# Moving most of the remaining query-projection quarters into the scheduled first phase, with a new modulation split, load order and attention-phase pumping

A Trainium2 kernel in Tile, reviewed for correctness before it was run.

## The reference

~~~python
import math
import jax, jax.numpy as jnp
from jax import lax
import numpy as np
D_MODEL = 2048
BATCH = 1
SEQ = 256
DEPTH = 1
N_MIXERS = 2
ATTN_HEAD_DIM = 64
ATTN_Q_HEADS = D_MODEL // ATTN_HEAD_DIM
ATTN_KV_HEADS = 8
ATTN_GROUP = ATTN_Q_HEADS // ATTN_KV_HEADS
WINDOW = 128
ATTN_BLOCK = 128
ROPE_THETA = 10000.0
ATTN_QKV_W = (ATTN_Q_HEADS + 2 * ATTN_KV_HEADS) * ATTN_HEAD_DIM
MLSTM_HEADS = 4
MLSTM_DV = D_MODEL // MLSTM_HEADS
MLSTM_DK = MLSTM_DV // 2
MLSTM_CHUNK = 64
MLSTM_QK_W = MLSTM_HEADS * MLSTM_DK
MLSTM_V_W = MLSTM_HEADS * MLSTM_DV
MLSTM_IN_W = 2 * MLSTM_QK_W + 2 * MLSTM_V_W + 4 * MLSTM_HEADS
D_FF = 4 * D_MODEL
DEEPNORM_ALPHA = (2.0 * DEPTH) ** 0.25
DEEPNORM_BETA = (8.0 * DEPTH) ** -0.25
LN_EPS = 1e-5
HEAD_NORM_EPS = 1e-6
kernel_name = 'hybrid_swa_sink_mlstm_deepnorm_adaln'
def layer_norm(x, g, b):
    xf = x.astype(jnp.float32)
    mu = jnp.mean(xf, axis=-1, keepdims=True)
    var = jnp.mean(jnp.square(xf - mu), axis=-1, keepdims=True)
    y = (xf - mu) * lax.rsqrt(var + LN_EPS)
    return (y * g.astype(jnp.float32) + b.astype(jnp.float32)).astype(x.dtype)
def rope_cos_sin(positions):
    inv_freq = 1.0 / (ROPE_THETA ** (jnp.arange(0, ATTN_HEAD_DIM, 2, dtype=jnp.float32) / ATTN_HEAD_DIM))
    ang = positions.astype(jnp.float32)[..., None] * inv_freq
    ang = jnp.concatenate([ang, ang], axis=-1)
    return jnp.cos(ang), jnp.sin(ang)
def apply_rope(t, cos, sin):
    t1, t2 = jnp.split(t, 2, axis=-1)
    rot = jnp.concatenate([-t2, t1], axis=-1)
    return (t * cos + rot * sin).astype(t.dtype)
def windowed_gqa_sink(h, positions, w_qkv, b_qkv, sink, w_o, b_o):
    B, S, _ = h.shape
    nb = S // ATTN_BLOCK
    proj = h @ w_qkv + b_qkv
    q, k, v = jnp.split(proj, [ATTN_Q_HEADS * ATTN_HEAD_DIM,
                               (ATTN_Q_HEADS + ATTN_KV_HEADS) * ATTN_HEAD_DIM], axis=-1)
    q = q.reshape(B, S, ATTN_KV_HEADS, ATTN_GROUP, ATTN_HEAD_DIM)
    k = k.reshape(B, S, ATTN_KV_HEADS, ATTN_HEAD_DIM)
    v = v.reshape(B, S, ATTN_KV_HEADS, ATTN_HEAD_DIM)
    cos, sin = rope_cos_sin(positions)
    q = apply_rope(q, cos[:, :, None, None, :], sin[:, :, None, None, :])
    k = apply_rope(k, cos[:, :, None, :], sin[:, :, None, :])
    qb = q.reshape(B, nb, ATTN_BLOCK, ATTN_KV_HEADS, ATTN_GROUP, ATTN_HEAD_DIM)
    pad = ((0, 0), (ATTN_BLOCK, ATTN_BLOCK), (0, 0), (0, 0))
    kp = jnp.pad(k, pad).reshape(B, nb + 2, ATTN_BLOCK, ATTN_KV_HEADS, ATTN_HEAD_DIM)
    vp = jnp.pad(v, pad).reshape(B, nb + 2, ATTN_BLOCK, ATTN_KV_HEADS, ATTN_HEAD_DIM)
    kw = jnp.concatenate([kp[:, :-2], kp[:, 1:-1], kp[:, 2:]], axis=2)
    vw = jnp.concatenate([vp[:, :-2], vp[:, 1:-1], vp[:, 2:]], axis=2)
    s = jnp.einsum('bnqhgd,bnkhd->bnhgqk', qb, kw).astype(jnp.float32) * (ATTN_HEAD_DIM ** -0.5)
    blk = jnp.arange(nb)[:, None, None] * ATTN_BLOCK
    qpos = blk + jnp.arange(ATTN_BLOCK)[None, :, None]
    kpos = blk - ATTN_BLOCK + jnp.arange(3 * ATTN_BLOCK)[None, None, :]
    valid = (jnp.abs(kpos - qpos) <= WINDOW) & (kpos >= 0) & (kpos < S)
    s = jnp.where(valid[None, :, None, None], s, -jnp.inf)
    sk = sink.astype(jnp.float32).reshape(1, 1, ATTN_KV_HEADS, ATTN_GROUP, 1, 1)
    m = jnp.maximum(jnp.max(s, axis=-1, keepdims=True), sk)
    p = jnp.exp(s - m)
    p = p / (jnp.sum(p, axis=-1, keepdims=True) + jnp.exp(sk - m))
    o = jnp.einsum('bnhgqk,bnkhd->bnqhgd', p.astype(vw.dtype), vw)
    o = o.reshape(B, S, ATTN_Q_HEADS * ATTN_HEAD_DIM)
    return o @ w_o + b_o
def mlstm_chunkwise(q, k, v, log_i, log_f):
    Z, S, H, _ = q.shape
    L = MLSTM_CHUNK
    nc = S // L
    def to_chunks(t):
        t = t.reshape((Z, nc, L) + t.shape[2:])
        return jnp.moveaxis(jnp.swapaxes(t, 2, 3), 1, 0)
    qc, kc, vc = to_chunks(q), to_chunks(k), to_chunks(v)
    lic, lfc = to_chunks(log_i), to_chunks(log_f)
    tril = jnp.tril(jnp.ones((L, L), dtype=bool))
    def body(carry, inp):
        C, n, m = carry
        qq, kk, vv, li, lf = inp
        g = jnp.cumsum(lf, axis=-1)
        G = g[..., -1]
        a = g + m[..., None]
        Dm = g[..., :, None] - g[..., None, :] + li[..., None, :]
        Dm = jnp.where(tril, Dm, -jnp.inf)
        m_t = jnp.maximum(a, jnp.max(Dm, axis=-1))
        ea = jnp.exp(a - m_t)
        sc = jnp.einsum('zhtd,zhsd->zhts', qq, kk) * jnp.exp(Dm - m_t[..., None])
        num = ea[..., None] * jnp.einsum('zhtd,zhdv->zhtv', qq, C) + jnp.einsum('zhts,zhsv->zhtv', sc, vv)
        den = ea * jnp.einsum('zhtd,zhd->zht', qq, n) + jnp.sum(sc, axis=-1)
        hh = num / jnp.maximum(jnp.abs(den), jnp.exp(-m_t))[..., None]
        w_log = G[..., None] - g + li
        m_new = jnp.maximum(G + m, jnp.max(w_log, axis=-1))
        decay = jnp.exp(G + m - m_new)
        w = jnp.exp(w_log - m_new[..., None])
        C_new = decay[..., None, None] * C + jnp.einsum('zhs,zhsd,zhsv->zhdv', w, kk, vv)
        n_new = decay[..., None] * n + jnp.einsum('zhs,zhsd->zhd', w, kk)
        return (C_new, n_new, m_new), hh
    init = (jnp.zeros((Z, H, MLSTM_DK, MLSTM_DV), jnp.float32),
            jnp.zeros((Z, H, MLSTM_DK), jnp.float32),
            jnp.full((Z, H), -1e30, jnp.float32))
    _, hs = lax.scan(body, init, (qc, kc, vc, lic, lfc))
    hs = jnp.swapaxes(jnp.moveaxis(hs, 0, 1), 2, 3)
    return hs.reshape(Z, S, H, MLSTM_DV)
def bidir_mlstm(h, w_in, b_in, norm_w, w_o, b_o):
    B, S, _ = h.shape
    proj = h @ w_in + b_in
    q, k, v, o, gates = jnp.split(proj, [MLSTM_QK_W, 2 * MLSTM_QK_W, 2 * MLSTM_QK_W + MLSTM_V_W,
                                         2 * MLSTM_QK_W + 2 * MLSTM_V_W], axis=-1)
    f32 = jnp.float32
    q = q.astype(f32).reshape(B, S, MLSTM_HEADS, MLSTM_DK) * (MLSTM_DK ** -0.5)
    k = k.astype(f32).reshape(B, S, MLSTM_HEADS, MLSTM_DK)
    v = v.astype(f32).reshape(B, S, MLSTM_HEADS, MLSTM_DV)
    gates = gates.astype(f32).reshape(B, S, 4, MLSTM_HEADS)
    both = lambda fw, bw: jnp.concatenate([fw, jnp.flip(bw, axis=1)], axis=0)
    log_i = both(gates[:, :, 0], gates[:, :, 2])
    log_f = jax.nn.log_sigmoid(both(gates[:, :, 1], gates[:, :, 3]))
    hz = mlstm_chunkwise(both(q, q), both(k, k), both(v, v), log_i, log_f)
    hsum = hz[:B] + jnp.flip(hz[B:], axis=1)
    mu = jnp.mean(hsum, axis=-1, keepdims=True)
    var = jnp.mean(jnp.square(hsum - mu), axis=-1, keepdims=True)
    hn = (hsum - mu) * lax.rsqrt(var + HEAD_NORM_EPS)
    hn = hn * norm_w.astype(f32).reshape(MLSTM_HEADS, MLSTM_DV)
    y = jax.nn.sigmoid(o.astype(f32)) * hn.reshape(B, S, MLSTM_V_W)
    return y.astype(h.dtype) @ w_o + b_o
def sq_relu_mlp(h, w1, b1, w2, b2):
    u = jnp.square(jax.nn.relu(h @ w1 + b1))
    return u @ w2 + b2
def setup_inputs(seed: int = 0) -> dict:
    key = jax.random.key(seed)
    ks = jax.random.split(key, 24)
    n_attn = (DEPTH + 1) // N_MIXERS
    n_ml = DEPTH // N_MIXERS
    f32 = jnp.float32
    def w(k, shape, fan_in, gain=1.0):
        return jax.random.normal(k, shape, f32) * (gain * fan_in ** -0.5)
    def small(k, shape, s=0.02):
        return jax.random.normal(k, shape, f32) * s
    x = jax.random.normal(ks[0], (BATCH, SEQ, D_MODEL), f32)
    c = jax.random.normal(ks[1], (BATCH, D_MODEL), f32)
    positions = jnp.broadcast_to(jnp.arange(SEQ, dtype=jnp.int32)[None, :], (BATCH, SEQ))
    attn_w_qkv = w(ks[2], (n_attn, D_MODEL, ATTN_QKV_W), D_MODEL)
    attn_b_qkv = small(ks[3], (n_attn, ATTN_QKV_W))
    attn_sink = jax.random.normal(ks[4], (n_attn, ATTN_Q_HEADS), f32)
    attn_w_o = w(ks[5], (n_attn, ATTN_Q_HEADS * ATTN_HEAD_DIM, D_MODEL), ATTN_Q_HEADS * ATTN_HEAD_DIM, DEEPNORM_BETA)
    attn_b_o = small(ks[6], (n_attn, D_MODEL))
    mlstm_w_in = w(ks[7], (n_ml, D_MODEL, MLSTM_IN_W), D_MODEL)
    f_bias = jnp.linspace(3.0, 6.0, MLSTM_HEADS, dtype=f32)
    gate_bias = jnp.zeros((4, MLSTM_HEADS), f32).at[1].set(f_bias).at[3].set(f_bias)
    base_bias = jnp.concatenate([jnp.zeros((MLSTM_IN_W - 4 * MLSTM_HEADS,), f32), gate_bias.reshape(-1)])
    mlstm_b_in = small(ks[8], (n_ml, MLSTM_IN_W), 0.1) + base_bias
    mlstm_norm_w = 1.0 + small(ks[9], (n_ml, MLSTM_V_W))
    mlstm_w_o = w(ks[10], (n_ml, MLSTM_V_W, D_MODEL), MLSTM_V_W, DEEPNORM_BETA)
    mlstm_b_o = small(ks[11], (n_ml, D_MODEL))
    mod_w = w(ks[12], (DEPTH, D_MODEL, 6 * D_MODEL), D_MODEL, 0.5)
    mod_b = small(ks[13], (DEPTH, 6 * D_MODEL))
    mlp_w1 = w(ks[14], (DEPTH, D_MODEL, D_FF), D_MODEL)
    mlp_b1 = small(ks[15], (DEPTH, D_FF))
    mlp_w2 = w(ks[16], (DEPTH, D_FF, D_MODEL), D_FF, DEEPNORM_BETA)
    mlp_b2 = small(ks[17], (DEPTH, D_MODEL))
    ln_mix_g = 1.0 + small(ks[18], (DEPTH, D_MODEL))
    ln_mix_b = small(ks[19], (DEPTH, D_MODEL))
    ln_mlp_g = 1.0 + small(ks[20], (DEPTH, D_MODEL))
    ln_mlp_b = small(ks[21], (DEPTH, D_MODEL))
    return {'x': x, 'c': c, 'positions': positions,
            'attn_w_qkv': attn_w_qkv, 'attn_b_qkv': attn_b_qkv, 'attn_sink': attn_sink,
            'attn_w_o': attn_w_o, 'attn_b_o': attn_b_o,
            'mlstm_w_in': mlstm_w_in, 'mlstm_b_in': mlstm_b_in, 'mlstm_norm_w': mlstm_norm_w,
            'mlstm_w_o': mlstm_w_o, 'mlstm_b_o': mlstm_b_o,
            'mod_w': mod_w, 'mod_b': mod_b,
            'mlp_w1': mlp_w1, 'mlp_b1': mlp_b1, 'mlp_w2': mlp_w2, 'mlp_b2': mlp_b2,
            'ln_mix_g': ln_mix_g, 'ln_mix_b': ln_mix_b, 'ln_mlp_g': ln_mlp_g, 'ln_mlp_b': ln_mlp_b}
def reference(x, c, positions, attn_w_qkv, attn_b_qkv, attn_sink, attn_w_o, attn_b_o,
              mlstm_w_in, mlstm_b_in, mlstm_norm_w, mlstm_w_o, mlstm_b_o,
              mod_w, mod_b, mlp_w1, mlp_b1, mlp_w2, mlp_b2,
              ln_mix_g, ln_mix_b, ln_mlp_g, ln_mlp_b):
    c_act = jax.nn.silu(c)
    for i in range(DEPTH):
        mod = c_act @ mod_w[i] + mod_b[i]
        sh_m, sc_m, g_m, sh_f, sc_f, g_f = jnp.split(mod, 6, axis=-1)
        hmix = x * (1.0 + sc_m[:, None, :]) + sh_m[:, None, :]
        j = i // N_MIXERS
        if i % N_MIXERS == 0:
            y = windowed_gqa_sink(hmix, positions, attn_w_qkv[j], attn_b_qkv[j], attn_sink[j],
                                  attn_w_o[j], attn_b_o[j])
        else:
            y = bidir_mlstm(hmix, mlstm_w_in[j], mlstm_b_in[j], mlstm_norm_w[j],
                            mlstm_w_o[j], mlstm_b_o[j])
        x = layer_norm(DEEPNORM_ALPHA * x + (1.0 + g_m[:, None, :]) * y, ln_mix_g[i], ln_mix_b[i])
        hff = x * (1.0 + sc_f[:, None, :]) + sh_f[:, None, :]
        y = sq_relu_mlp(hff, mlp_w1[i], mlp_b1[i], mlp_w2[i], mlp_b2[i])
        x = layer_norm(DEEPNORM_ALPHA * x + (1.0 + g_f[:, None, :]) * y, ln_mlp_g[i], ln_mlp_b[i])
    return x
_drawn_inputs = setup_inputs
def setup_inputs(seed=0):
    import zlib
    import numpy as np
    out = dict(_drawn_inputs(seed))
    spreads = {}
    factors = {'attn_b_qkv': 5.293,
     'attn_sink': 8.0,
     'attn_b_o': 3.078,
     'mlp_b1': 4.324,
     'mlp_b2': 19.104,
     'ln_mix_g': 2.722,
     'ln_mix_b': 2.784,
     'ln_mlp_g': 8.314,
     'ln_mlp_b': 7.972}
    for name, (base, spread) in spreads.items():
        noise = np.random.default_rng([zlib.crc32(name.encode()), seed]).standard_normal(out[name].shape)
        drawn = base * np.exp(spread * noise) if base else spread * noise
        out[name] = __import__('jax').numpy.asarray(drawn.astype(out[name].dtype))
    for name, factor in factors.items():
        out[name] = (out[name] * factor).astype(out[name].dtype)
    return out
~~~

## The kernel before

This version passed the check below.

Parts that the change does not touch are left out, as marked.

~~~python
import math
from contextlib import ExitStack
import numpy as np
import concourse.bass as bass
import concourse.tile as tile
from concourse import mybir
from concourse._compat import with_exitstack
from concourse.masks import make_identity
F32 = mybir.dt.float32
F32R = mybir.dt.float32r
I32 = mybir.dt.int32
AF = mybir.ActivationFunctionType
OP = mybir.AluOpType
AX = mybir.AxisListType
PSUM = bass.MemoryType.PSUM
D = 2048
S = 256
NT = S // 128
NK = D // 128
QKV = 3072
FF = 8192
DH = 64
NH = 32
ALPHA = 2.0 ** 0.25
LN_EPS = 1e-5
NEG = -1.0e30
BLK = 4
PRE = 2
OUT_AT = 5
X_AT = 11
SLOT_FILL = (1, 1, 1, 1, 1, 1, 1, 2, 2, 2, 2, 2, 2, 2, 2, 2, 2, 2, 2, 2, 1, 0, 0)
MIXG = (1,) * 16
MIXP = tuple(int(k not in (4, 6, 8, 10, 12, 14)) for k in range(16))
FFG = (4, 4, 4, 4)
FFP = (2, 2, 4, 0)
GMP = 1
CORD = [4, 0, 5, 1, 2, 3]
UNITS = [(k, p) for k in range(NK) for p in range(3)]
RAWS = 5
MORE = 3
NHIGH = 5
NLOW = 5
VECS = 2
def mod_chunks():
    out = []
    for which, sizes, prods in (("m", MIXG, MIXP), ("f", FFG, FFP)):
        k0 = 0
        for nk, p in zip(sizes, prods):
            out += [("w" + which, p, k0, i) for i in range(2 * p)]
            out += [("c" + which, n, k, 0) for k in range(k0 + p, k0 + nk) for n in range(2)]
            k0 += nk
    for which, p in (("m", GMP), ("f", 0)):
        out += [("rg" + which, h, i, 0) for h in range(p) for i in range(8)]
        out += [("cg" + which, 0, k, 0) for k in range(8 * p, NK)]
    return {c: i for i, c in enumerate(out)}
MODS = mod_chunks()
SEQ = [(0, [1, 2]), (1, [3]), (2, []), ((0, 3), [4]), ((0, 4), [5]), (3, [6]), (4, [7]), (5, []), ((1, 3), [8]), ((1, 4), [9]), (6, [10]), (7, [11]), (8, [12]), ((2, 3), [13]), (9, [14]), (10, [15]), (11, [])]
XK = {0: 2, 2: 2, 4: 4, 8: 4, 12: 4}
def first_loads():
    out = [("m", 0, 0), ("m", 0, 1)]
    for n, ks in SEQ:
        out.append(("w", n))
        out += [("m", k, i) for k in ks for i in range(2)]
    return out
def first_order():
    cost = dict(gP=1.1, gD=2.37, r=.27, c=.3, a=.16, H=.55, T=.42, S=.42, h=1.0, l=1.18, u=1.37, e=.6, sp=.85, cp=.6)
    ops = {}
    def op(key, eng, after, rank, kind=None):
        ops[key] = eng, cost[kind or key[0]], after, rank
    for k in range(NK):
        g0, g1 = ("g", k, 0), ("g", k, 1)
        if MIXP[k]:
            op(g0, "PE", [("m", k, 0)], 0, "gP")
            op(g1, "PE", [("m", k, 1), g0], 0, "gP")
            op(("r", k), "ACT", [g1], 0)
            op(("c", k), "PE", [("r", k)], 0)
            op(("a", k), "DVE", [("c", k)], 0)
        else:
            for i, g in enumerate((g0, g1)):
                op(g, "DVE", [("m", k, i), ("cp", 3)], 2, "gD")
            op(("a", k), "DVE", [g0, g1], 0)
        op(("H", k), "ACT", [("a", k)], 0)
        op(("T", k), "DVE", [("a", k)], 1)
        op(("S", k), "DVE", [("H", k), ("T", k)], 0)
    halves, last, freed = [], {"e": [("cp", 3)]}, []
    for n, _ in SEQ:
        q = type(n) is tuple
        for x in range(2):
            h, l = ("h", n, x), ("l", n, x)
            op(h, "ACT", [("w", n)] + [("h",) + v for v in halves[-1:]], 1)
            op(l, "DVE", [h] + [("l",) + v for v in halves[-1:]], 1)
            if len(halves) >= NHIGH:
                ops[h][2].append(freed[len(halves) - NHIGH])
            if len(halves) >= NLOW:
                ops[l][2].append(freed[len(halves) - NLOW])
            halves.append((n, x))
            freed.append(("u", n, 2 + x if q else 2 * x + 1))
        for i in range(4):
            ks = range(4 * n[0], 4 * n[0] + 4) if q else [UNITS[4 * n + i][0]]
            after = [("l", n, i % 2 if q else i // 2)] + [("S", k) for k in ks] + last.get(q, [])
            if q and i % 2 == 0:
                after += last.get("e", [])
            op(("u", n, i), "PE", after, 3)
            last[q] = [("u", n, i)]
            if q and i % 2:
                op(("e", n, i // 2), "DVE" if n[0] else "ACT", [("u", n, i)], 1)
                last["e"] = [("e", n, i // 2)]
    for i in range(4):
        op(("sp", i), "PE", [("cp", i - 1)] if i else [("u", SEQ[0][0], 1)], 4)
        op(("cp", i), "ACT", [("sp", i)], 0)
    loads = first_loads()
    frees = {("g",) + v[1:] if v[0] == "m" else ("l", v[1], 1) for v in loads}
    land, done, engine, slots, out, at = {}, {}, dict(PE=0.0, ACT=0.0, DVE=0.0), [0.0] * (RAWS + MORE), [], 4.6
    ranks = {k: i for i, k in enumerate(ops)}
    while ops:
        while len(land) < len(loads) and slots:
            v = loads[len(land)]
            d = 2.47 * (1 + XK.get(v[1], 0) / 4 * (v[0] == "m" and v[2] == 0 and v[1] > 0))
            at = max(at, slots.pop(0) + 2.6) + d
            land[v] = at + .1
        best = None
        for key, (eng, d, after, rank) in ops.items():
# ... lines 123 to 131 left out
            else:
                if best is None or (round(t, 2), rank, ranks[key]) < best[0]:
                    best = (round(t, 2), rank, ranks[key]), key, t
        _, key, t = best
# ... lines 136 to 142 left out
ORDER_ONLY = mybir.DependencyInfo(mybir.DependencyClass.NoSync, mybir.DependencyReason.DATA)
@with_exitstack
def hybrid_kernel(ctx: ExitStack, tc: tile.TileContext, a, out: bass.AP):
    nc = tc.nc
    cst = ctx.enter_context(tc.tile_pool(name="cst", bufs=1))
    sml = ctx.enter_context(tc.tile_pool(name="sml", bufs=4))
    raws = ctx.enter_context(tc.tile_pool(name="raws", bufs=RAWS))
    whp = ctx.enter_context(tc.tile_pool(name="whp", bufs=NHIGH))
    wlp = ctx.enter_context(tc.tile_pool(name="wlp", bufs=NLOW))
    gen = ctx.enter_context(tc.tile_pool(name="gen", bufs=20))
    psum = ctx.enter_context(tc.tile_pool(name="psum", bufs=8, space=PSUM))
    def bank(name="pa"):
        return psum.tile([128, 512], F32, name=name, tag="bank")
    dram = ctx.enter_context(tc.tile_pool(name="dram", bufs=1, space=bass.MemoryType.DRAM))
    early = ExitStack()
    ctx.push(early.__exit__)
    raws2 = early.enter_context(tc.tile_pool(name="raws2", bufs=MORE))
    more = []
    def g4b(dt=F32):
        if not more:
            early.close()
            more.append(ctx.enter_context(tc.tile_pool(name="gen2", bufs=2 * MORE)))
        return more[0].tile([128, 1024], dt, tag="g4b", name="g4b")
    def g4(dt=F32):
        return gen.tile([128, 1024], dt, tag="g4", name="g4")
    def f32(x):
        return x.bitcast(F32)
    pack = cst.tile([128, 274], F32, name="pack")
# ... lines 171 to 176 left out
    ident = cst.tile([128, 128], F32, name="ident")
# ... lines 178 to 181 left out
    eps = cst.tile([128, 1], F32, name="eps")
    nc.vector.memset(eps, LN_EPS)
    both = cst.tile([128, 2], F32, name="both")
# ... lines 185 to 188 left out
    nsnk = cst.tile([128, NH], F32, name="nsnk")
    nc.vector.tensor_scalar_mul(nsnk, snk, -1.0)
    cact = cst.tile([128, NK], F32, name="cact")
# ... lines 192 to 194 left out
    def masks():
        msk = cst.tile([128, NT, NT * 128], F32, name="msk")
# ... lines 197 to 202 left out
    trig = cst.tile([128, 2, 3, NT, 32], F32, name="trig")
    def rotary_tables():
        tmp = g4()
        posf = cst.tile([128, NT], F32, name="posf")
# ... lines 207 to 253 left out
    cb = cst.tile([128, D], F32, name="cb")
    class Stream:
# ... lines 256 to 272 left out
        def loads(self):
            while len(self.raw) < len(self.q) and self.free:
# ... lines 275 to 277 left out
                r = self.home[-1].tile([128, 2048], F32, name="raw")
                nc.sync.dma_start(r, self.q[len(self.raw)][0])
                self.raw.append(r)
        def freed(self, n):
            if self.deep or self.home[n] is raws:
                self.free.append(self.home[n])
        def pinned(self, i):
            if self.pin:
                tc.keep_in_program_order(i)
        def low(self):
            n = len(self.ls)
            r, kept = self.src[n]
            l = (g4, g4b)[kept - 1](F32R) if kept else wlp.tile([128, 1024], F32R, name="wl")
# ... lines 291 to 294 left out
        def pump(self, vecs, must=0):
            while len(self.ls) < must or self.at < len(self.q):
                self.loads()
                n = len(self.hs)
                if len(self.ls) < n - 1 and len(self.ls) - self.used < self.nl or len(self.ls) < min(must, n):
                    self.low()
                    continue
                if self.at >= len(self.q) or self.at == self.stop:
                    return
                assert self.at < len(self.raw)
                src, use, kept = self.q[self.at]
                if use is not None:
                    if not vecs and n >= must:
                        return
                    vecs = max(vecs - 1, 0)
# ... lines 310 to 312 left out
                    continue
                if n >= must and (n - self.used >= self.nh or kept):
                    return
                if self.at in self.gated:
                    self.gated.pop(self.at)(self.raw[self.at])
                h = (g4, g4b)[kept - 1](F32R) if kept else whp.tile([128, 1024], F32R, name="wh")
# ... lines 319 to 325 left out
        def half(self, at):
            n = len(self.hs)
            h = whp.tile([128, 1024], F32R, name="wh")
# ... lines 329 to 338 left out
        def main(self):
            i = self.im
            self.pump(self.pace, 2 * i + 2)
            self.im += 1
            return self.halves(i)
# ... lines 344 to 348 left out
        def done(self, go=True):
            self.used += 1
            if go:
                self.pump(self.pace)
        def vecs(self, n):
            for _ in range(n):
# ... lines 355 to 361 left out
    S = Stream()
    class Mod:
# ... lines 364 to 374 left out
        def quad(self, lhsT, rhs, stop):
            w = self.w
            for j in range(4):
                i = nc.tensor.matmul(self.ps[32 * j:32 * j + 32, :w], lhsT[j] if type(lhsT) is list else lhsT,
                                     rhs[j], start=self.first, stop=stop)
                if j == 0:
                    S.pinned(i)
                    if S.behind and S.prev is not None:
                        tc.add_manual_dep(i.ins, S.prev.name, ORDER_ONLY, reason="behind")
            self.first = False
        def step(self, raw):
# ... lines 386 to 391 left out
            for k in range(kc):
                kt = i * kc + k
                if self.pairs:
                    if k % 2 == 0:
                        cols = [cact[:, kt + j // 2:kt + j // 2 + 1].to_broadcast([128, 32]) for j in range(4)]
                        self.quad(cols, [r[:, k // 2, j] for j in range(4)], last and k == kc - 2)
                else:
                    self.quad(cact[:, kt:kt + 1].to_broadcast([128, 32]), [r[:, k, j] for j in range(4)],
                              last and k == kc - 1)
            if last and not self.at:
                self.out()
        def out(self):
            self.r = sml.tile([128, 256], F32, name="mrow", bufs=1)
# ... lines 405 to 413 left out
    class Group:
# ... lines 415 to 421 left out
        def set(self, rows, cols):
            self.todo = []
            while rows or cols:
                if rows:
                    self.todo.append(rows.pop(0))
# ... lines 427 to 435 left out
        def columns(self):
            p, k0 = self.p, self.k0
            if p < self.nk:
                d, b = (v[:, :, k0 + p:k0 + self.nk] for v in (self.dst, self.mb))
                nc.vector.tensor_tensor(d, d, b, op=OP.add)
            if not p:
                return
            r = self.m.r
# ... lines 444 to 454 left out
                for n in range(2):
                    d, b = (u[:, n, k0:k0 + 4].rearrange("p (j h) -> p j h", j=2) for u in (self.dst, self.mb))
                    nc.vector.tensor_tensor(d, v[:, 2 * n:2 * n + 2], b, op=OP.add)
                return
            nc.vector.tensor_tensor(self.dst[:, :, k0:k0 + p], v, self.mb[:, :, k0:k0 + p], op=OP.add)
        def turned(self):
            self.pt = self.m.ps[:, 128:130]
            S.pinned(nc.tensor.matmul(self.pt, self.m.r[:, :128], both, start=True, stop=True))
        def added(self):
            k = slice(self.k0, self.k0 + 1)
            d, b = self.dst[:, :, k], self.mb[:, :, k]
            v = self.pt.rearrange("p (n k) -> p n k", n=2) if self.p else d
            S.pinned(nc.vector.tensor_tensor(d, v, b, op=OP.add))
    class Gate(Group):
        def __init__(self, which, p, gb):
            self.row = dram.tile([1, D], F32, name="row" + which)
            rows, cols, self.p, self.gb = [], [], p, gb
            self.ms = []
            for h in range(p):
                m = Mod([MODS["rg" + which, h, i, 0] for i in range(8)], 256)
                m.out = lambda m=m, h=h: self.rows(m, h)
                self.ms.append(m)
                rows += [(m, i) for i in range(8)]
            self.col = cst.tile([128, NK], F32, name="col" + which)
            cols = [(Col(MODS["cg" + which, 0, k, 0], self.col[:, k:k + 1]), 0)
                    for k in range(8 * p, NK)]
            self.set(rows, cols)
        def rows(self, m, h):
            pt = bank("pt")
            r = sml.tile([128, 256], F32, name="mrow", bufs=1)
            nc.scalar.copy(r, m.ps[:, :256])
            for x in range(2):
                nc.tensor.transpose(pt[:, x * 128:x * 128 + 128], r[:, x * 128:x * 128 + 128], ident)
            v = pt[:, :256].rearrange("p (x j q) -> p j x q", x=2, j=4)[:, :, :, 0]
            d = self.col[:, 8 * h:8 * h + 8].rearrange("p (j x) -> p j x", j=4)
            b = self.gb[:, 8 * h:8 * h + 8].rearrange("p (j x) -> p j x", j=4)
            nc.vector.tensor_tensor(d, v, b, op=OP.add)
        def spread(self, g):
            d, b = self.col[:, 8 * self.p:], self.gb[:, 8 * self.p:]
            nc.vector.tensor_tensor(d, d, b, op=OP.add)
            pt = bank("pt")
            nc.tensor.matmul(pt[:NK, :128], self.col, ident, start=True, stop=True)
            r = sml.tile([NK, 128], F32, name="grow", bufs=1)
            nc.scalar.copy(r, pt[:NK, :128])
            nc.gpsimd.dma_start(self.row.rearrange("o (k n) -> (o k) n", k=NK), r)
            for h in range(2):
                nc.gpsimd.dma_start(g[h], self.row[:, h * 1024:h * 1024 + 1024].partition_broadcast(128))
            return lambda c: g[c // 2][:, (c % 2) * 512:(c % 2) * 512 + 512]
    def groups(which, sizes, prods, mb, dst):
        out, k0 = [], 0
        for nk, p in zip(sizes, prods):
            out.append(Group(which, k0, nk, p, mb, dst))
            k0 += nk
        return out
    modm = cst.tile([128, 2, NK], F32, name="modm")
    modf = cst.tile([128, 2, NK], F32, name="modf")
    m_mix = groups("m", MIXG, MIXP, modmb, modm)
    m_ff = groups("f", FFG, FFP, modfb, modf)
    m_gm = Gate("m", GMP, gateb[:, 0])
    m_gf = Gate("f", 0, gateb[:, 1])
    LATE = [(3, 3), (2, 4), (3, 4), (0, 5), (1, 5), (2, 5), (3, 5)]
    wq = lambda g, p: S.plan(a["wqkv"][12 + (p - 3) * 4 + g])
    FIRST = first_loads()
    for v in FIRST:
        if v[0] == "m":
            if v[1] in XK and v[1] and v[2] == 0:
                S.side[len(S.q)] = lambda k=v[1]: load_x(k)
            m_mix[v[1]].plan()
        elif type(v[1]) is tuple:
            wq(*v[1])
        else:
            S.plan(a["wqkv"][v[1]])
    late = [m_gm, m_ff[0], m_ff[1], m_ff[2]]
    lp = [0]
    def plan_late(n):
        for _ in range(n):
            while lp[0] < len(late) and late[lp[0]].planned == late[lp[0]].n:
                lp[0] += 1
            if lp[0] < len(late):
                late[lp[0]].plan()
    OUTS = [(c, j) for j in range(4) for c in range(4)]
    for n in range(-PRE, OUT_AT + 16):
        plan_late(SLOT_FILL[n + PRE])
        if n == X_AT:
            S.side[len(S.q)] = lambda: load_rows()
        if n + PRE < len(LATE):
            wq(*LATE[n + PRE])
        elif n >= OUT_AT:
            S.plan(a["wo"][OUTS[n - OUT_AT]])
    S.stop = len(S.q)
    W1_FILL = [1, 1, 1, 0, 1, 1, 1, 3, 0, 0, 0, 0, 0, 0, 0, 0]
    W1A = [(kg, fq) for p in ((0, 1), (2, 3)) for q in ((0, 1), (2, 3)) for kg in p for fq in q]
    S.plan(a["w1a"][W1A[0]])
    plan_late(4)
    for n, (kg, fq) in enumerate(W1A):
        left = [m.n - m.planned for m in m_ff]
        for _ in range(max(W1_FILL[n], left[2] if n == 6 else 0, left[2] + left[3] if n == 8 else 0)):
            m_ff[2 if m_ff[2].planned < m_ff[2].n else 3].plan()
        if n:
            S.plan(a["w1a"][kg, fq])
    NF = FF // 128 // BLK
    for blk in range(BLK):
        for f in range(NF):
            if blk:
                if blk == 1 and f % 2:
                    if f == 1:
                        first_gf = len(S.q)
                    m_gf.plan()
                S.plan(a["w1b"][(blk - 1) * NF + f])
        for c in range(4):
            for kg in range(4):
                if blk == 1 and kg % 2:
                    m_gf.plan()
                if blk == BLK - 1 and c == 3:
                    S.gated[len(S.q)] = lambda raw: gate(raw, g2(3))
                S.plan(a["w2"][blk, c, kg], None, max(kg - 1, 0) if blk == BLK - 1 and c == 3 else 0)
    acc, xts, held, xs = {}, {}, {}, []
    def part(tiles, t, c):
        return tiles[c][:, t * 512:t * 512 + 512]
    def mm3(ps, xh, xl, wh, wl, start, stop):
        S.pinned(nc.tensor.matmul(ps, xh, wh, start=start, stop=False))
# ... lines 576 to 588 left out
    def part_of(k, x):
        if k // 4 not in held:
            held[k // 4] = g4(F32R), g4(F32R)
        return held[k // 4][x][:, k % 4 * 256:k % 4 * 256 + 256]
    def modulated(x, k):
        sc, sh = modm[:, 0, k:k + 1], modm[:, 1, k:k + 1]
        if x == "H":
            S.pinned(nc.scalar.activation(part_of(k, 0), xts[k], AF.Identity, scale=sc, bias=sh))
        elif x == "T":
            full[k] = sml.tile([128, 512], F32, name="xm", tag="t2", bufs=3)[:, :256]
            S.pinned(nc.vector.tensor_scalar(full[k], xts[k], sc, sh, op0=OP.mult, op1=OP.add))
        else:
            S.pinned(nc.vector.tensor_sub(part_of(k, 1), full.pop(k), f32(part_of(k, 0))))
            xts.pop(k)
    full = {}
    half = {}
    def evict(c, pss):
        new = c not in acc
        if new:
            acc[c] = (g4b if late_tiles else g4)()
        for t in range(NT):
            bq(pss[t], c)
            add_part(pss[t], t, c, new)
    def banks():
        return [bank() for _ in range(NT)]
    sums = [banks() for _ in range(3)]
    gv = bank("gv")
    for k, m in enumerate(m.m for m in m_mix if m.m is not None):
        m.at = lambda k=k: gv[:, k % 2 * 256:k % 2 * 256 + 256]
    def unit(wh, wl, n, i):
        k, p = UNITS[4 * n + i]
        hh, hl = held[k // 4]
        for t in range(NT):
            s = slice(k % 4 * 256 + t * 128, k % 4 * 256 + t * 128 + 128)
            mm3(sums[p][t], hh[:, s], hl[:, s], wh(i), wl(i), k == 0, False)
        if k == NK - 1:
            evict(CORD[p], sums[p])
    quarter_of = {}
    def quarter(wh, wl, g, p, i):
        hh, hl = held[g]
        t = i // 2
        if i % 2 == 0:
            quarter_of[g, p, t] = bank()
        for k in (i % 2 * 2, i % 2 * 2 + 1):
            s = slice(k * 256 + t * 128, k * 256 + t * 128 + 128)
            mm3(quarter_of[g, p, t], hh[:, s], hl[:, s], wh(k), wl(k), k == 0, k == 3)
    def spread(c):
        if c == 0:
            spread_to.append(bank())
        ps = spread_to[0]
        for k in range(4):
            kt = 4 * c + k
            i = nc.tensor.matmul(ps[:, k * 128:k * 128 + 128], cact[:, kt:kt + 1].to_broadcast([128, 128]), ident,
                                 start=True, stop=True)
            if k == 0:
                S.pinned(i)
    spread_to = []
    late_tiles = []
    def add_part(ps, t, c, new):
        d = acc[c][:, t * 512:t * 512 + 512]
        if new:
            S.pinned(nc.scalar.copy(d, ps))
        else:
            S.pinned(nc.vector.tensor_add(d, d, ps))
    BEGIN = [(3, 3), (2, 4), (0, 5)]
    def qkv(g, p):
        hh, hl = held[g]
        wh, wl = S.main()
        c = CORD[p]
        pss = half.pop(c, None) or banks()
        for k2 in (0, 2):
            for t in range(NT):
                for k in (k2, k2 + 1):
                    s = slice(k * 256 + t * 128, k * 256 + t * 128 + 128)
                    mm3(pss[t], hh[:, s], hl[:, s], wh(k), wl(k), k == 0 and (g, p) in BEGIN, False)
            S.done()
            if k2 == 0:
                yield
        if g < 3:
            half[c] = pss
        else:
            evict(c, pss)
    def run(gen, mid=()):
        next(gen)
        for f in mid:
            f()
        for _ in gen:
            pass
    def idle(n):
        ps = bank()
        for _ in range(n):
            tc.keep_in_program_order(nc.tensor.matmul(
                ps, onesr, onesr[:, None, :].to_broadcast([128, 4, 128]), start=True, stop=True))
    load_x(0)
    split_bias, bq = bias_rows(a["bqkv"], QKV)
    msk = masks()
    for _ in rotary_tables():
        pass
    S.pin = True
    idle(12)
    S.loads()
    nth = {n: i for i, (n, _) in enumerate(SEQ)}
    load_of = {v: i for i, v in enumerate(FIRST)}
    for op, *v in first_order():
        if op == "g":
            k, i = v
            S.take(load_of["m", k, i])
            if k == 0:
                idle((5, 2)[i])
        elif op == "r":
            m_mix[v[0]].m.out()
        elif op == "c":
            m_mix[v[0]].turned()
            if v[0] == 0:
                idle(4)
        elif op == "a":
            m_mix[v[0]].added()
        elif op in "HTS":
            modulated(op, v[0])
            if op == "S" and v[0] == 1:
                split_bias()
        elif op == "h":
            S.half(load_of["w", v[0]])
        elif op == "l":
            S.low()
        elif op == "u":
            n, i = v
            w = S.halves(nth[n])
            if type(n) is tuple:
                quarter(*w, *n, i)
            else:
                unit(*w, n, i)
        elif op == "e":
            (g, p), t = v
            if g == 0 and t == 0:
                acc[CORD[p]] = g4()
            add_part(quarter_of.pop((g, p, t)), t, CORD[p], g == 0)
# ... lines 726 to 729 left out
        S.loads()
    S.passed(len(FIRST), len(SEQ))
    S.pin = S.deep = False
    S.pace = VECS
    def rope(c, which):
        A, B = acc[c], (g4b if late_tiles else g4)()
# ... lines 736 to 763 left out
    def scores(n):
# ... lines 765 to 773 left out
        P = g4()
        nm = sml.tile([128, 4], F32, name="nm")
# ... lines 776 to 782 left out
        es = sml.tile([128, 4], F32, name="es")
        nc.vector.tensor_add(es, nm, snk[:, hs])
        sm = sml.tile([128, 4], F32, name="sm")
# ... lines 786 to 792 left out
    def normalise(n):
        P, sm, es = PS.pop(n)
        rs = sml.tile([128, 4], F32, name="rs")
        nc.vector.tensor_add(rs, sm, es)
        if n == 15:
            warm = sml.tile([128, 4], F32, name="warm")
# ... lines 799 to 804 left out
    def probs_T(n):
        P = PP.pop(n)
# ... lines 807 to 814 left out
    def values(n):
# ... lines 816 to 820 left out
        for rp in range(2):
            for kt in range(NT):
                for s in range(2):
                    c = kt * 512 + (2 * j + s) * 64
                    nc.tensor.matmul(po[64 * s:64 * s + 64, rp * 256:rp * 256 + 256], acc[5][:, c:c + 64],
                                     PT[n - 1 + rp][:, kt * 512 + s * 256:kt * 512 + s * 256 + 256],
                                     start=kt == 0 and rp == 0, stop=kt == 1 and rp == 1)
        nc.scalar.copy(oh, po)
        return lambda: nc.vector.tensor_sub(ol, po, f32(oh))
    def add_gated(ps, t, c, gt, stats):
        tmp = sml.tile([128, 512], F32, name="tmp", tag="t2", bufs=3)
# ... lines 832 to 842 left out
    def norm_scalars(st, mid=None):
        pin = tc.keep_in_program_order if mid else lambda i: i
        mv = sml.tile([128, 2], F32, name="mv")
        pin(nc.vector.bn_aggr(mv, st))
        ve = sml.tile([128, 1], F32, name="ve")
        pin(nc.vector.tensor_scalar_add(ve, mv[:, 1:2], LN_EPS))
        sd = sml.tile([128, 1], F32, name="sd")
        nc.scalar.activation(sd, ve, AF.Sqrt)
        if mid:
            mid(mv)
        r0 = sml.tile([128, 1], F32, name="r0")
        pin(nc.vector.reciprocal(r0, sd))
        q = sml.tile([128, 1], F32, name="qq")
# ... lines 856 to 860 left out
    def normed(c, t):
        mv, rstd, _ = sc[t]
        z = part(xs, t, c)
        if t and c == 0:
            nm = sml.tile([128, 1], F32, name="nmr")
# ... lines 866 to 871 left out
    def project(c, j):
        pss = [bank() for _ in range(NT)]
        last = j == 3 and c == 3
        wh, wl = S.main()
        oh, ol = oT[j]
# ... lines 877 to 880 left out
        if last:
            for t in range(NT):
# ... lines 883 to 885 left out
                else:
# ... lines 887 to 889 left out
                    S.nh, S.nl = 2, 0
                    S.pump(4)
                add_gated(pss[t], t, c, g1, st)
                sc.append(norm_scalars(st[t]))
                normed(0, t)
            S.nl = 2
            S.pump(0, 2 * S.im + 2)
            S.nh, S.nl, S.pin = NHIGH, NLOW, False
            return
# ... lines 899 to 904 left out
        for t, ps in enumerate(pss):
            if j == 0 and t == 0:
                ys[c] = g4b()
            y = part(ys, t, c)
# ... lines 909 to 913 left out
                add_gated(ps, t, c, g1, st)
        if j == 2:
            project_0(c)
    def project_0(c):
        for t in range(NT):
            y, z = part(ys, t, c), part(xs, t, c)
            nc.vector.tensor_mul(y, y, g1(c))
            nc.vector.scalar_tensor_tensor(z, z, ALPHA, y, op0=OP.mult, op1=OP.add)
    a2 = cst.tile([128, NK], F32, name="a2")
    b2 = cst.tile([128, NK], F32, name="b2")
    def ff_columns(g):
        m_ff[g].columns()
        s = slice(4 * g, 4 * g + 4)
        scf, shf = modf[:, 0], modf[:, 1]
        nc.vector.tensor_mul(a2[:, s], lnT[:, 0, s], scf[:, s])
        nc.vector.tensor_mul(b2[:, s], lnT[:, 1, s], scf[:, s])
        nc.vector.tensor_add(b2[:, s], b2[:, s], shf[:, s])
    S.nh, S.nl = NHIGH, NLOW
    kA = whole(rope(4, 0))
    run(qkv(*LATE[0]))
    qA[0] = whole(rope(0, 1))
    kT = []
    run(qkv(*LATE[1]), [lambda: kT.append(heads_T(kA))])
    kT = kT[0]
    qT[0] = heads_T(qA[0])
    def mids(n):
        out = []
        if 0 < n <= 16:
            out.append(lambda: probs_T(n - 1))
        if n < 16:
            out.append(lambda: normalise(n))
        return out
    todo = []
    S.behind = True
    for n in range(OUT_AT + 16):
        j, i = n // 4, n % 4
        if n < 16:
            scores(n)
        for f in todo:
            f()
        todo = []
        if n == 3:
            assert all(h is raws for h in S.home[S.at:]), "an early buffer is still in use"
            late_tiles.append(1)
        w = iter(())
        if n + PRE < len(LATE):
            w = qkv(*LATE[n + PRE])
        elif n >= OUT_AT:
            if n == OUT_AT:
                bo = bias_all(a["bo"], [g4b(), g4b()])
            w = project(*OUTS[n - OUT_AT])
        mid = mids(n)
        if j < 3:
            if i == 1:
                turn = rope(j + 1, 1)
                mid += [lambda: next(turn), lambda: next(turn)]
            if i == 2:
                mid.append(lambda: qA.__setitem__(j + 1, next(turn)))
            if i == 2:
                mid.append(lambda: qT.__setitem__(j + 1, heads_T(qA[j + 1])))
        next(w, None)
        for f in mid:
            f()
        next(w, None)
        if 0 < n <= 16 and n % 2 == 0:
            todo.append(values(n - 1))
        if n == 11:
            g1 = m_gm.spread([g4(), g4()])
            st = [sml.tile([128, 4, 6], F32, name=f"st{t}", bufs=2) for t in range(NT)]
        if n == 17:
            ff_columns(0)
    def ff_input(g):
        both, hf = [g4(F32R), g4(F32R)], g4()
        for kp in range(2):
            pt = bank("pt")
            for i in range(2):
                k = 4 * g + 2 * kp + i
                for t in range(NT):
                    nc.tensor.transpose(pt[:, i * 256 + t * 128:i * 256 + t * 128 + 128],
                                        part(xs, t, k // 4)[:, (k % 4) * 128:(k % 4) * 128 + 128], ident)
            for i in range(2):
                k = 4 * g + 2 * kp + i
                s = slice((2 * kp + i) * 256, (2 * kp + i) * 256 + 256)
                hh, hl = (both[kp][:, i * 512 + x * 256:i * 512 + x * 256 + 256] for x in range(2))
                nc.scalar.activation(hh, pt[:, i * 256:i * 256 + 256], AF.Identity,
                                     scale=a2[:, k:k + 1], bias=b2[:, k:k + 1])
                if i:
                    nc.scalar.activation(hf[:, s], pt[:, i * 256:i * 256 + 256], AF.Identity,
                                         scale=a2[:, k:k + 1], bias=b2[:, k:k + 1])
                else:
                    nc.vector.tensor_scalar(hf[:, s], pt[:, i * 256:i * 256 + 256], a2[:, k:k + 1],
                                            b2[:, k:k + 1], op0=OP.mult, op1=OP.add)
                nc.vector.tensor_sub(hl, hf[:, s], f32(hh))
        return both
    def ff_in(k):
        return h2[k // 4][k % 4 // 2][:, k % 2 * 512:k % 2 * 512 + 512]
    h2 = [ff_input(0)]
    for c in range(1, 4):
        for t in range(NT):
            normed(c, t)
    def square_split(ps, ft, n, u, at):
        rl = sml.tile([128, 512], F32, name="rl", tag="t2", bufs=3)
        e = n * 256
        for i in range(n):
            s = slice(i * 256, i * 256 + 256)
            nc.scalar.activation(rl[:, s], ps[:, s], AF.Relu, bias=b1[:, ft + i:ft + i + 1])
        uf = sml.tile([128, 512], F32, name="uf", tag="t2", bufs=3)
        nc.vector.tensor_mul(uf[:, :e], rl[:, :e], rl[:, :e])
        nc.scalar.copy(u[:, at:at + e], uf[:, :e])
        nc.vector.tensor_sub(u[:, 512 + at:512 + at + e], uf[:, :e], f32(u[:, at:at + e]))
    def square_halves(ps, ft, u, at):
        v = sml.tile([128, 512], F32, name="rl", tag="t2", bufs=3)
        nc.scalar.activation(v[:, 256:], ps[:, 256:], AF.Identity, bias=b1[:, ft:ft + 1])
        nc.vector.tensor_add(v[:, :256], v[:, 256:], ps[:, :256])
        uf = sml.tile([128, 512], F32, name="uf", tag="t2", bufs=3)[:, :256]
        nc.vector.scalar_tensor_tensor(uf, v[:, :256], 0.0, v[:, :256], op0=OP.max, op1=OP.mult)
        h, l = u[:, at:at + 256], u[:, 512 + at:512 + at + 256]
        nc.scalar.copy(h, uf)
        nc.vector.tensor_sub(l, uf, f32(h))
    g2 = None
    uacc = [g4() for _ in range(4)]
    us = []
    opened = {}
    for n, (kg, fq) in enumerate(W1A):
# ... lines 1038 to 1042 left out
        for fp in range(2):
# ... lines 1044 to 1046 left out
            for fi in range(2):
                o = ps[:, fi * 256:fi * 256 + 256]
                for k in range(4):
                    w = (fp * 2 + fi) * 4 + k
                    hb = ff_in(4 * kg + k)
                    hh, hl = hb[:, :256], hb[:, 256:]
                    new, end = kg % 2 == 0 and fi + k == 0, kg % 2 == 1 and fi == 1 and k == 3
                    nc.tensor.matmul(o, wh(w, 128), hh, start=new, stop=False)
                    nc.tensor.matmul(o, wh(w, 128), hl, start=False, stop=False)
# ... lines 1056 to 1058 left out
            if kg == 1:
                i = nc.scalar.copy(av, ps)
                if n in (6, 7):
                    tc.add_manual_dep(i.ins, S.last[2 * S.im + 1].ins.name, ORDER_ONLY, reason="behind")
# ... lines 1063 to 1067 left out
    def ff_hidden(blk):
        nonlocal g2
        us = []
        for f in range(NF):
# ... lines 1072 to 1082 left out
            square_halves(ps, ft, us[-1], (f % 2) * 256)
            if blk == 2 and f == 1:
                g2 = m_gf.spread([g4b(), g4b()])
        return us
    def ff_mm(ps, us, kg, t, w, start, stop, ks=range(4)):
        wh, wl = w
        for k in ks:
            n = 4 * kg + k
            s = slice((n % 2) * 256 + t * 128, (n % 2) * 256 + t * 128 + 128)
            u = us[n // 2]
            mm3(ps, u[:, :512][:, s], u[:, 512:][:, s], wh(k), wl(k), start and k == 0, stop and k == 3)
    def ff_out(blk, us, c):
        pss = [bank() for _ in range(NT)]
# ... lines 1096 to 1105 left out
    for blk in range(BLK - 1):
        if blk:
            us = ff_hidden(blk)
        for c in range(4):
            if blk == 1:
                gb = [sml.tile([128, 512], F32, name="gb", tag="t2", bufs=3) for _ in range(2)]
# ... lines 1112 to 1130 left out
    st = [sml.tile([128, 4, 6], F32, name=f"st{t}", bufs=2) for t in range(NT)]
# ... lines 1132 to 1148 left out
    for t in range(NT):
# ... lines 1150 to 1152 left out
        if t:
            end = S.prev.name
            tail = {}
            turn = [sml.tile([128, 512], F32, name="turn", tag="t2", bufs=3)[:, :128] for _ in range(2)]
# ... lines 1157 to 1159 left out
            for c in (0, 1):
                tail[c] = bank()
                i = nc.tensor.matmul(tail[c], ident, part(xs, t, c), start=True, stop=False)
                tc.add_manual_dep(i.ins, end, ORDER_ONLY, reason="behind")
            end = i.ins.name
            warm = bank()
            for k in range(4):
                i = nc.tensor.matmul(warm, us[0][:, :128], ws[0][0](k % 4), start=True, stop=True)
                tc.add_manual_dep(i.ins, end, ORDER_ONLY, reason="behind")
# ... lines 1169 to 1194 left out
        sdx = sml.tile([128, 1], F32, name="nmr")
# ... lines 1196 to 1267 left out
def kernel(**inputs):
# ... lines 1269 to 1272 left out
    for name, v in _layout(inputs).items():
        arrays[f"in_{name}"] = v
        aps[name] = nc.dram_tensor(f"in_{name}", v.shape, mybir.dt.from_np(v.dtype), kind="ExternalInput").ap()
    out = nc.dram_tensor("out_0", (S, D), F32, kind="ExternalOutput").ap()
# ... lines 1277 to 1281 left out
~~~

## The change

The scheduled first phase now computes nine of the twelve quarter products for the last three query chunks, so only the quarters of the last contraction group, `(3, 3)`, `(3, 4)` and `(3, 5)`, remain for the attention phase. `SEQ` interleaves the extra weight loads with the modulation chunks, and `MIXP` rebalances which of those chunks run on the tensor engine and which on the vector engine. `SLOT_FILL` moves later modulation vectors into the attention slots that no longer have a projection. In those slots explicit `S.pump(1)` calls spread the vector work around the transposes and normalisation.

~~~diff
--- before.py
+++ after.py
@@ -27,11 +27,11 @@
 BLK = 4
 PRE = 2
 OUT_AT = 5
 X_AT = 11
-SLOT_FILL = (1, 1, 1, 1, 1, 1, 1, 2, 2, 2, 2, 2, 2, 2, 2, 2, 2, 2, 2, 2, 1, 0, 0)
+SLOT_FILL = (1, 1, 2, 3, 2, 2, 2, 2, 2, 2, 2, 2, 2, 1, 2, 1, 1, 1, 1, 1, 1, 0, 0)
 MIXG = (1,) * 16
-MIXP = tuple(int(k not in (4, 6, 8, 10, 12, 14)) for k in range(16))
+MIXP = tuple(int(k not in (6, 7, 9, 11, 12, 13, 15)) for k in range(16))
 FFG = (4, 4, 4, 4)
 FFP = (2, 2, 4, 0)
 GMP = 1
 CORD = [4, 0, 5, 1, 2, 3]
@@ -53,9 +53,9 @@
         out += [("rg" + which, h, i, 0) for h in range(p) for i in range(8)]
         out += [("cg" + which, 0, k, 0) for k in range(8 * p, NK)]
     return {c: i for i, c in enumerate(out)}
 MODS = mod_chunks()
-SEQ = [(0, [1, 2]), (1, [3]), (2, []), ((0, 3), [4]), ((0, 4), [5]), (3, [6]), (4, [7]), (5, []), ((1, 3), [8]), ((1, 4), [9]), (6, [10]), (7, [11]), (8, [12]), ((2, 3), [13]), (9, [14]), (10, [15]), (11, [])]
+SEQ = [(0, []), (1, [1, 2, 3]), (2, []), ((0, 5), []), ((0, 3), []), (3, [4, 5, 6]), ((0, 4), []), (4, [7]), ((1, 4), []), (5, []), ((1, 5), [8]), (6, [9]), ((1, 3), []), (7, [10, 11]), ((2, 5), []), (8, [12]), ((2, 3), []), (9, [13]), ((2, 4), [14]), (10, []), (11, [15])]
 XK = {0: 2, 2: 2, 4: 4, 8: 4, 12: 4}
 def first_loads():
     out = [("m", 0, 0), ("m", 0, 1)]
     for n, ks in SEQ:
@@ -511,9 +511,9 @@
     m_mix = groups("m", MIXG, MIXP, modmb, modm)
     m_ff = groups("f", FFG, FFP, modfb, modf)
     m_gm = Gate("m", GMP, gateb[:, 0])
     m_gf = Gate("f", 0, gateb[:, 1])
-    LATE = [(3, 3), (2, 4), (3, 4), (0, 5), (1, 5), (2, 5), (3, 5)]
+    LATE = [(3, 3), (3, 4), (3, 5)]
     wq = lambda g, p: S.plan(a["wqkv"][12 + (p - 3) * 4 + g])
     FIRST = first_loads()
     for v in FIRST:
         if v[0] == "m":
@@ -649,9 +649,9 @@
         if new:
             S.pinned(nc.scalar.copy(d, ps))
         else:
             S.pinned(nc.vector.tensor_add(d, d, ps))
-    BEGIN = [(3, 3), (2, 4), (0, 5)]
+    BEGIN = []
     def qkv(g, p):
         hh, hl = held[g]
         wh, wl = S.main()
         c = CORD[p]
@@ -970,10 +970,18 @@
             if i == 2:
                 mid.append(lambda: qA.__setitem__(j + 1, next(turn)))
             if i == 2:
                 mid.append(lambda: qT.__setitem__(j + 1, heads_T(qA[j + 1])))
+        if n + PRE >= len(LATE) and n < OUT_AT:
+            S.pump(1)
+            for f in mid[:1]:
+                f()
+            S.pump(1)
+            for f in mid[1:]:
+                f()
+            S.pump(1)
         next(w, None)
-        for f in mid:
+        for f in mid if n + PRE < len(LATE) or n >= OUT_AT else ():
             f()
         next(w, None)
         if 0 < n <= 16 and n % 2 == 0:
             todo.append(values(n - 1))
~~~

## The check

The check is the build for the chip, then a run in the instruction-level simulator with its race detector on. The run must end, and the outputs must be finite and agree with the reference within bounds. The ways it can end:

A. it passes
B. a data race: two accesses to the same memory (SBUF, PSUM or DRAM) that nothing orders, a PSUM bank conflict among them
C. a semaphore race: a wait that different increments can meet, or an increment or clear that is not ordered with a wait and can change what the wait sees
D. deadlock or hang: instructions wait on each other for ever, whether the build finds the cycle, the simulator stops, or the run times out
E. NaN or inf turns up in an output or on the way
F. wrong values: finite, but they differ from the reference by more than the check allows
G. a read of memory that was never written or still holds another tile's data, or an access out of bounds
H. the build refuses the kernel: no space, an operand or instruction that the hardware rules do not allow, or a check of the builder such as low-precision accumulation
I. the chip stops the program with an error

## The review, before the run

**Coverage of the new order.** `SEQ` holds units 0 to 11 in order, modulation columns 1 to 15 once each, and the nine pairs g = 0..2, p = 3..5. With `LATE` that makes all twelve quarters. For each p, g = 0 comes first, so `acc[CORD[p]] = g4()` runs before any add.

**Scheduler progress.** Every column a quarter needs is loaded before that quarter. Some units wait for a later column: unit 0 needs column 1, unit 1 needs 1 and 2, unit 3 needs 4 and 5, unit 6 needs 9, unit 7 needs 10, unit 9 needs 13 and unit 11 needs 15. Eight raw slots and five halves leave room for those loads. No cycle was found.

**Fill counts.** `SLOT_FILL` still has 23 entries and sums to 34. The 16 `m_gm` chunks are planned by n = 6, before `spread` at n = 11. The 24th chunk, which completes `m_ff[0]`, is planned by n = 10, before `ff_columns(0)` at n = 17.

**Early buffers.** After the first phase at most eight loads are ahead: v, L0, v, L1, v, v, L2, v. `qkv(3, 5)` at n = 0 forces the queue past L2, and three pumps at n = 1 pass the eighth. The `all(h is raws ...)` assertion at n = 3 should hold.

**SBUF slots.** The visible first-phase peak is 8 `held` plus 6 `acc` tiles and a few x tiles, against 20 in `gen`. `acc[3]` moves from `gen2` to `gen`, but `held[0..2]` are free earlier. This looks safe.

**First-phase banks.** Six `sums`, `gv` and one quarter or spread bank make eight. The `e` dependency serialises quarter banks.

**New pump block.** It covers n = 1..4, where `w` is empty. Each callback in `mid` runs exactly once, and the conditional in the later `for` skips the repeat.

**Shared `gv` bank.** `turned()` uses `start=True` in a bank where another `Mod` may be accumulating. If it fell between that Mod's two chunks, the second chunk would overwrite the first. The back-to-back loads `[1, 2, 3]` make this more plausible than before. The omitted scheduler lines may prevent it, so it remains a secondary suspicion.

**Least trusted: the start flag in `qkv`.** The first product uses `k == 0 and (g, p) in BEGIN`. The old list named the first late quarter of each chunk: `(3, 3)` for p = 3, `(2, 4)` for p = 4, `(0, 5)` for p = 5. Now each late quarter is the only one of its chunk, so the list should be `(3, 3)`, `(3, 4)`, `(3, 5)`. It is `[]`.

The first-phase quarters do not open these banks. `quarter` uses its own `quarter_of` bank and its result goes to SBUF through `add_part`. `half` is empty, so `half.pop(c, None) or banks()` takes two fresh banks for each late call. `mm3` passes `start=start`, now always False, and `bq` only adds at the end of the group.

All eight physical banks have been used by then. The `sums` banks and quarter banks had all 512 columns written on 128 partitions. The Trainium skill's PSUM page says a matmul without the first flag adds wherever the written bit is set, and that a new use of the bank does not clear bits. The late products therefore add onto old projection sums or other old bank contents.

`evict` finds `c` already in `acc` and adds that polluted bank into `acc[1]`, `acc[2]` and `acc[3]`. Those are 24 of the 32 query heads. The stale terms are finite and comparable in size to projections, so scores and probabilities change well beyond rounding. Tile orders the reuse of the slot, so this is not a race, and softmax subtracts its maximum, so no overflow is expected. The main alternative is that the simulator treats the accumulation as a refused read of an earlier tile.

Chances: A 6%, B 2%, C 1%, D 4%, E 2%, F 60%, G 21%, H 3%, I 1%.

Forecast: F

## The result

The version read memory that it had not written, or went out of bounds.

~~~text
RuntimeError: Attempt to read data for psum tensor pa_1526 (id: 32) accessed memory that's potentially conflicting with
  - pa_1405 (line 155, id: 30)
~~~

## The repair

A later version passed the same check. Against the failing version:

~~~diff
--- before.py
+++ after.py
@@ -644,19 +644,19 @@
                 S.pinned(i)
     spread_to = []
     late_tiles = []
     def add_part(ps, t, c, new):
         d = acc[c][:, t * 512:t * 512 + 512]
         if new:
             S.pinned(nc.scalar.copy(d, ps))
         else:
             S.pinned(nc.vector.tensor_add(d, d, ps))
-    BEGIN = []
+    BEGIN = LATE
     def qkv(g, p):
         hh, hl = held[g]
         wh, wl = S.main()
         c = CORD[p]
         pss = half.pop(c, None) or banks()
         for k2 in (0, 2):
             for t in range(NT):
                 for k in (k2, k2 + 1):
                     s = slice(k * 256 + t * 128, k * 256 + t * 128 + 128)
~~~

## Why

**The fault.** The change leaves `LATE = [(3, 3), (3, 4), (3, 5)]` and sets `BEGIN = []`. In `qkv` the start flag of each product is `k == 0 and (g, p) in BEGIN`, which is now False in every call. `mm3` passes it on as `start=start`, so no matmul of a late quarter opens its accumulation group.

The banks of these groups are new tiles. In the version before, `(2, 4)`, `(0, 5)`, `(1, 5)` and `(2, 5)` had g < 3, so they stored their banks with `half[c] = pss`, and a later quarter of the same chunk continued them. With g = 3 in all three late pairs, `half` is never filled, and `half.pop(c, None) or banks()` always calls `banks()`. The earlier quarters of the same chunks are no substitute: `quarter` accumulates in its own `quarter_of` bank, and `add_part` moves the result to `acc` in SBUF.

**From the fault to the message.** Eight slots serve the tag `bank`, and the first phase has used all of them: six `sums`, `gv`, and what is left for the `idle`, spread and quarter tiles. A tile from `banks()` therefore takes over memory that an earlier tile filled. With `start=False` the first product adds to what stands in PSUM wherever the written bit is set, so it reads before the new tile has written anything. The simulator refuses most reads of bytes that still belong to an earlier tile. The message has that form: a read for `pa_1526` meets memory of `pa_1405`. Both carry the name `pa`, the default of `bank`, and line 155 counts out to the `psum.tile` call inside it.

**The repair.** It is one line, `BEGIN = LATE`. `LATE` is defined earlier in the same function and lists exactly the three pairs, each the only late quarter of its chunk. For each of the two banks of a call, the first matmul of the product with k = 0 now has `start=True` and overwrites, and k = 1 to 3 accumulate on it. This cures the fault: the group no longer depends on the old contents of the bank. It does not merely quiet the checker.

**What has nothing to do with it.** The repair changes no other line, and the repaired version passed. So `SLOT_FILL`, `MIXP`, `SEQ`, the shortened `LATE` and the new block of `S.pump(1)` calls stand as they were and meet the check. The same holds for the doubts about the shared `gv` bank and the early-buffer assertion. Shortening `LATE` did make the old start list wrong: of its three pairs only `(3, 3)` is still late.

**Not settled.** The message names no instruction and no engine. It does not say which late pair or which `t` owns `pa_1526`, nor which earlier call made `pa_1405`. That the reader is the first product of a `qkv` call is inferred from the code and from the one-line repair. The body of `mm3` after its first matmul is among the lines left out.

## On a chip

The fault would do harm on a chip too, as wrong numbers without an error. The Trainium skill's page "PSUM — Partial Sum Buffer" says that a matmul without the first flag adds where the written bit is set and overwrites where it is clear, and that such mistakes raise no error. How much of `acc[1]`, `acc[2]` and `acc[3]` would be polluted depends on what last used each bank, and no chip run is shown.

## The review in hindsight

The review named the cause exactly: `BEGIN` is `[]` and should list `(3, 3)`, `(3, 4)`, `(3, 5)`. That is the list the repair supplies. It chose another letter, F at 60% against G at 21%.

The step that went wrong is the one from an accumulation onto old bank contents to finite pollution in 24 heads. It took for granted that the run would get as far as comparing outputs. The sentence "Tile orders the reuse of the slot, so this is not a race" is right, but slot order does not make the old bytes the property of the new tile.

The review had both facts it needed: `half.pop(c, None) or banks()` gives a fresh tile, and "All eight physical banks have been used by then". The first access to that tile is an accumulating matmul, which is a read of an earlier tile's memory. The simulator refuses such a read at that instruction, before `evict` adds that bank to `acc`. The review mentioned this only as "the main alternative".

A smaller gap lies in the claim that the late products "add onto old projection sums or other old bank contents". On a chip that holds only where the written bit is set. The review argued this for the `sums` and quarter banks, but not for `gv` or for tiles that used a bank between the first phase and a late call.

## What to carry to other kernels

When work moves between phases, recheck every list that says which call opens a PSUM accumulation group: in a fresh tile that was not zeroed first, check that the first matmul into each bank and quadrant has `start=True`, and that no later one clears a group still open there. A list derived from the schedule is safer than a second one kept by hand; `BEGIN = LATE` fits here because each chunk has one late quarter, and would restart open groups under the old `LATE`. When forecasting how a missing start fails, ask what the first accumulating matmul reads. In a reused slot the simulator can stop at that read, while a chip may run on with wrong sums.
